# A change to a kernel

A Trainium2 kernel in Tile. Each change is traced through the code before it is run; then its result is given, and at the end why.

## The inputs

From the reference program:

~~~python
D_MODEL = 1024
BATCH = 1
SEQ = 1024
DEPTH = 1
DEC_BATCH = 1
DEC_SEQ = 512
PAST_LEN = 128
A_HEADS = 8
A_HEAD_DIM = 128
A_WIDTH = A_HEADS * A_HEAD_DIM
B_WIDTH = D_MODEL
CONV_WIDTH = 3
CHUNK = 64
EPS = 1e-6
F_MIN = 1e-20
SPLIT_WIDTHS = (A_WIDTH, A_WIDTH, A_WIDTH, A_WIDTH, A_WIDTH, B_WIDTH, B_WIDTH, B_WIDTH, B_WIDTH, D_MODEL, D_MODEL)
PROJ_WIDTH = sum(SPLIT_WIDTHS)
SPLIT_POINTS = tuple(sum(SPLIT_WIDTHS[:j + 1]) for j in range(len(SPLIT_WIDTHS) - 1))
kernel_name = "hgrn2_shortconv_gated_hybrid_encoder"
_drawn_inputs = setup_inputs
def setup_inputs(seed: int = 0) -> dict:
    key = jax.random.key(seed)
    ks = jax.random.split(key, 14)
    f32 = jnp.float32
    nrm = jax.random.normal
    return {
        "x_prompt": nrm(ks[0], (BATCH, SEQ, D_MODEL), f32),
        "x_sample": nrm(ks[1], (DEC_BATCH, DEC_SEQ, D_MODEL), f32),
        "norm_g": 1.0 + 0.05 * nrm(ks[2], (DEPTH, D_MODEL), f32),
        "w_in": nrm(ks[3], (DEPTH, D_MODEL, PROJ_WIDTH), f32) * (D_MODEL ** -0.5),
        "lb_fwd": 1.0 + 0.1 * nrm(ks[4], (DEPTH, A_WIDTH), f32),
        "lb_bwd": 1.0 + 0.1 * nrm(ks[5], (DEPTH, A_WIDTH), f32),
        "hnorm_g": 1.0 + 0.05 * nrm(ks[6], (DEPTH, A_WIDTH), f32),
        "conv_w": nrm(ks[7], (DEPTH, CONV_WIDTH, B_WIDTH), f32) * (CONV_WIDTH ** -0.5),
        "conv_b": 0.02 * nrm(ks[8], (DEPTH, B_WIDTH), f32),
        "w_a": nrm(ks[9], (DEPTH, A_WIDTH, D_MODEL), f32) * (A_WIDTH ** -0.5),
        "w_b": nrm(ks[10], (DEPTH, B_WIDTH, D_MODEL), f32) * (B_WIDTH ** -0.5),
        "w_o": nrm(ks[11], (DEPTH, D_MODEL, D_MODEL), f32) * (D_MODEL ** -0.5),
        "final_g": 1.0 + 0.05 * nrm(ks[12], (D_MODEL,), f32),
    }
def setup_inputs(seed=0):
    import zlib
    import numpy as np
    out = dict(_drawn_inputs(seed))
    spreads = {}
    factors = {'hnorm_g': 3.718, 'conv_b': 8.0}
    for name, (base, spread) in spreads.items():
        noise = np.random.default_rng([zlib.crc32(name.encode()), seed]).standard_normal(out[name].shape)
        drawn = base * np.exp(spread * noise) if base else spread * noise
        out[name] = __import__('jax').numpy.asarray(drawn.astype(out[name].dtype))
    for name, factor in factors.items():
        out[name] = (out[name] * factor).astype(out[name].dtype)
    return out
~~~

## The kernel

This version passes the check below. Parts that the changes do not touch are left out, as marked.

~~~python
from contextlib import ExitStack
from functools import partial
import numpy as np
import concourse.bass as bass
import concourse.tile as tile
from concourse import mybir
from concourse._compat import with_exitstack
F32 = mybir.dt.float32
F32R = mybir.dt.float32r
U8 = mybir.dt.uint8
AF = mybir.ActivationFunctionType
ALU = mybir.AluOpType
PSUM = bass.MemoryType.PSUM
DRAM = bass.MemoryType.DRAM
P = 128
D = 1024
NH = 8
KT = 8
TB = 512
CPB = TB // P
Q32 = 32
EPS = 1e-6
F_MIN = 1e-20
SMALL = (1, 2, 4, 8, 16)
LEVELS = SMALL + (32, 64)
SPLIT = {n: i * NH for i, n in enumerate(("q", "ff", "fb", "i", "za", "cB", "cC", "cx", "zb", "ga", "gb"))}
WARM = 14
PASSES = ((0, 0), (0, 1), (1, 0))
def ap(t, start, dims):
    full = t[:]
    return bass.AP(full.tensor, full.offset + start, [list(full.ap[0]), *[list(d) for d in dims]])
@with_exitstack
def trunk_kernel(ctx: ExitStack, tc: tile.TileContext, xs, w, outs, masks_d, ident_d):
    nc = tc.nc
    V, A, G, T = nc.vector, nc.scalar, nc.gpsimd, nc.tensor
    load = store = nc.sync.dma_start
    const = ctx.enter_context(tc.tile_pool(name="const", bufs=1))
    dram = ctx.enter_context(tc.tile_pool(name="dram", bufs=1, space=DRAM))
# ... lines 39 to 41 left out
    ident = const.tile([P, P], F32, name="ident")
    neghalf = const.tile([P, CPB], F32, name="neghalf")
    V.memset(neghalf, -0.5)
    def split(hi, lo, src):
        A.activation(hi, src, AF.Copy)
        V.tensor_tensor(lo, src, hi.bitcast(F32), op=ALU.subtract)
    def load_split(wp, src, shape, bufs=5):
        raw = wp.tile([P, 1024], F32, name="w_raw", bufs=2)
        hl = [wp.tile([P, 1024], F32R, name=f"w_{s}", bufs=bufs) for s in "hl"]
        load(raw.rearrange("p (a b) -> p a b", a=shape[0]), src)
        split(*hl, raw)
        return [t.rearrange("p (a b) -> p a b", a=shape[0]) for t in hl]
    def block_weights(wp, mat, j, bufs=5):
        return load_split(wp, mat[:, j * P:(j + 1) * P].rearrange("(k p) c -> p k c", p=P), (KT, P), bufs)
    def wide_weights(wp, mat, col, bufs=5):
        return [load_split(wp, mat[k2 * 256:(k2 + 1) * 256, col:col + 512].rearrange("(k p) c -> p k c", p=P), (2, 512), bufs)
                for k2 in range(4)]
    def mm_tokens(out, lhs, parts):
        for k in range(KT):
            for n, (a, b) in enumerate(PASSES):
                T.matmul(out, lhs(k, a), parts[k // 2][b][:, k % 2, :],
                         start=k == 0 and n == 0, stop=k == KT - 1 and n == 2)
    def mm_channels(out, whl, rhs):
        for k in range(KT):
            for n, (a, b) in enumerate(PASSES):
                T.matmul(out, whl[a][:, k, :], rhs(k, b), start=k == 0 and n == 0, stop=k == KT - 1 and n == 2)
    def rsqrt(pool, t, name):
        r = pool.tile(list(t.shape), F32, name=f"rs_{name}")
        G.tensor_tensor(r, t, neghalf[:, :t.shape[-1]], op=ALU.pow)
        return r
    def x_tile(pool, i):
        y = pool.tile([P, D], F32, name="x_sb", bufs=5)
        load(y, x_tiles[i])
        return y
    def normed(pool, i, gain, ahead=()):
        y = ahead.pop(0) if ahead else x_tile(pool, i)
        ss = pool.tile([P, 1], F32, name="ss")
        A.activation(pool.tile([P, D], F32, name="junk", bufs=1), y, AF.Square, scale=D ** -0.5, accum_out=ss)
        V.tensor_scalar_add(ss, ss, EPS)
        r = rsqrt(pool, ss, "x")
        for c in range(0, D, 512):
            V.scalar_tensor_tensor(y[:, c:c + 512], y[:, c:c + 512], r, gain[:, c:c + 512], op0=ALU.mult, op1=ALU.mult)
        return y
    keep = ctx.enter_context(tc.tile_pool(name="keep", bufs=1, reuse_waits="tile"))
    def slot(pool, i):
        return [pool.tile([P, 4, TB], F32R, name=f"s{i}_{x}") for x in "hl"]
    hs_d = dram.tile([P, KT, TB], F32, name="hs_d")
    v_d = dram.tile([12, P, D], F32, name="v_d")
    zg_d = dram.tile([NH, P, 2 * TB], F32, name="zg_d")
    fkq_d = [dram.tile([NH, P, 5, TB], F32, name=f"fkq_d{t}") for t in range(2)]
    def by_block(name):
        p, q = dram.tile([KT, P, 2 * TB], F32, name=f"{name}_p"), dram.tile([KT, P, TB], F32, name=f"{name}_s")
        return [p, q], [p[:, :, 0:TB], p[:, :, TB:2 * TB], q]
    (cz_x, cz_d), (oz_x, oz_d), (pb_x, _), (m_x, _), (ga_x, ga_d), (gb_x, gb_d) = (
        by_block(n) for n in ("cz", "oz", "pb", "m", "sga", "sgb"))
    sg_d = {"ga": ga_d, "gb": gb_d}
    def gate_value(out, z, h):
        A.activation(out, z, AF.Sigmoid)
        V.scalar_tensor_tensor(out, z, hgc[:, h:h + 1], out, op0=ALU.mult, op1=ALU.mult)
    def forget(f, k, raw, d, h):
        A.activation(f, raw, AF.Sigmoid)
        A.activation(k, raw, AF.Sigmoid, scale=-1.0)
        V.tensor_scalar(f, f, omls[d][:, h:h + 1], lbs[d][:, h:h + 1], op0=ALU.mult, op1=ALU.add)
        V.tensor_scalar_max(f, f, F_MIN)
        V.tensor_scalar_mul(k, k, omls[d][:, h:h + 1])
    def conv(out, u, j):
        n = out.shape[-1]
        V.tensor_scalar(out, u[:, 1:1 + n], cw[:, 1, j:j + 1], cb[:, j:j + 1], op0=ALU.mult, op1=ALU.add)
        V.scalar_tensor_tensor(out, u[:, 0:n], cw[:, 0, j:j + 1], out, op0=ALU.mult, op1=ALU.add)
        V.scalar_tensor_tensor(out, u[:, 2:2 + n], cw[:, 2, j:j + 1], out, op0=ALU.mult, op1=ALU.add)
    outer, right, left, order_pe = (ExitStack() for _ in range(4))
    with ExitStack() as st:
        pool = lambda name, **k: st.enter_context(tc.tile_pool(name=name, **k))
        hp = pool("htp", bufs=1, reuse_waits="tile")
        B = {n: slot(keep if i < 2 else hp, i) for i, n in enumerate(("B11", "T2", "T3", "T1", "B21", "T4", "B22"))}
        vst, p0st = ExitStack(), ExitStack()
        wv, pv = (vst.enter_context(tc.tile_pool(name=n, bufs=1)) for n in ("wv", "pv"))
        psv = vst.enter_context(tc.tile_pool(name="psv", bufs=1, space=PSUM))
        p0 = p0st.enter_context(tc.tile_pool(name="p0", bufs=2, side="right"))
        B["B12"] = [pv.tile([P, 4, TB], F32R, name=f"B12_{s}") for s in "hl"]
        def transposed(y, half):
            tp = psv.tile([P, 4, P], F32, name="tp", bufs=4)
            for k in range(4):
                T.transpose(tp[:, k, :], y[:, (4 * half + k) * P:(4 * half + k + 1) * P], ident)
            return tp
        def pure(c):
            for t in range(2):
                y = normed(p0, t * CPB + c, gain, x_ahead)
                for half in range(2):
                    n, cols = f"B{half + 1}{t + 1}", slice(c * P, (c + 1) * P)
                    tp = transposed(y, half)
                    split(*(z[:, :, cols] for z in B[n]), tp)
        def mixed(k):
            t = wp.tile([P, 4, TB], F32, name="w2_raw", bufs=2)
            q = {n: t[:, i, :] for i, n in enumerate(("B11", "B12", "B21", "B22"))}
            for n in q:
                V.tensor_tensor(q[n], B[n][0][:, k, :].bitcast(F32), B[n][1][:, k, :].bitcast(F32), op=ALU.add)
            for n, x, y in (("B11", "B12", "B11"), ("B12", "B22", "B12"), ("B22", "B22", "B11"), ("B21", "B21", "B22")):
                V.tensor_tensor(q[n], q[x], q[y], op=ALU.subtract)
            for n, x in (("T2", "B22"), ("T3", "B12"), ("T1", "B11"), ("T4", "B21")):
                split(*(z[:, k, :] for z in B[n]), q[x])
        def value_weights(col):
            parts = []
            for k in range(0, KT, 2):
                hl = [wv.tile([P, 2, 256], F32R, name=f"v_{s}", bufs=7) for s in "hl"]
                raw = wv.tile([P, 2, 256], F32, name="v_raw", bufs=2)
                c0 = SPLIT["i"] * P + col
                load(raw, w["w_in"][k * P:(k + 2) * P, c0:c0 + 256].rearrange("(k p) c -> p k c", p=P))
                split(*hl, raw)
                parts += [[z[:, i, :] for z in hl] for i in range(2)]
            return parts
        def prompt_values(col, parts, c):
            for t in range(2):
                pp = psv.tile([P, 256], F32, name="pp", bufs=4)
                for k in range(KT):
                    for m, (a, b) in enumerate(PASSES):
                        T.matmul(pp, B[f"B{k // 4 + 1}{t + 1}"][a][:, k % 4, c * P:(c + 1) * P], parts[k][b],
                                 start=k == 0 and m == 0, stop=k == KT - 1 and m == 2)
                s = pv.tile([P, 256], F32, name="st", bufs=2)
                A.copy(s, pp)
                store(v_d[t * CPB + c, :, col:col + 256], s)
        gain = p0.tile([P, D], F32, name="gain", bufs=1)
# ... lines 164 to 166 left out
        idle = p0.tile([P, P], F32, name="idle", bufs=1)
        V.memset(idle, 0.0)
        for n in range(WARM):
            T.matmul(psv.tile([P, 4, P], F32, name="tp", bufs=4)[:, 0, :], idle, idle, start=True, stop=True)
# ... lines 171 to 179 left out
        for c in range(CPB):
            y = normed(p0, 8 + c, gain)
            for half in range(2):
                t = p0.tile([P, 4, P], F32, name="hs")
# ... lines 184 to 187 left out
        for name, src in (("lbb", "lb_bwd"), ("lbf", "lb_fwd")):
            raw = const.tile([P, NH], F32, name=f"raw_{name}")
            load(raw, w[src].rearrange("o (h p) -> p (o h)", p=P))
            e = const.tile([P, NH], F32, name=f"e_{name}")
            V.tensor_tensor(e, raw, raw, op=ALU.subtract)
            A.activation(e, e, AF.Exp)
            r = const.tile([P, NH], F32, name=f"r_{name}")
            V.reciprocal(r, e)
            V.tensor_tensor(r, e, r, op=ALU.mult)
            lb = const.tile([P, NH], F32, name=name)
            V.tensor_tensor(lb, r, r, op=ALU.subtract)
            oml = const.tile([P, NH], F32, name=f"om_{name}")
# ... lines 200 to 202 left out
        hgc = const.tile([P, NH], F32, name="hgc")
        load(hgc, w["hnorm_g"].rearrange("o (h p) -> p (o h)", p=P))
        cw = const.tile([P, 3, NH], F32, name="cw")
        load(cw, w["conv_w"].rearrange("o t (j p) -> p (o t) j", p=P))
        cb = const.tile([P, NH], F32, name="cb")
        load(cb, w["conv_b"].rearrange("o (j p) -> p (o j)", p=P))
        mk_f = const.tile([P, len(SMALL) * Q32], F32, name="mk_f")
        load(mk_f, masks_d)
        mk = const.tile([P, len(SMALL), Q32], U8, name="mk")
# ... lines 212 to 214 left out
        cs = right.enter_context(tc.tile_pool(name="cs", bufs=1, side="right", reuse_waits="tile"))
        wp = st.enter_context(tc.tile_pool(name="wpp", bufs=1, side="right", reuse_waits="tile"))
# ... lines 217 to 225 left out
        def project2(n1, n2, j):
            raw = wp.tile([P, 4, TB], F32, name="w2_raw", bufs=2).rearrange("p (m a) (k c) -> p m (a k) c", m=2, c=P)
# ... lines 228 to 231 left out
            S = cp.tile([P, 4, 4, P], F32, name="w2_S", bufs=1)
            s1, s2, s3, s4 = (S[:, i, :, :] for i in range(4))
            V.tensor_tensor(s1, a21, a22, op=ALU.add)
            V.tensor_tensor(s2, s1, a11, op=ALU.subtract)
            V.tensor_tensor(s3, a11, a21, op=ALU.subtract)
            V.tensor_tensor(s4, a12, s2, op=ALU.subtract)
            def prod(src, b):
                hl = [wp.tile([P, 4, P], F32R, name=f"w2_{s}", bufs=4) for s in "hl"]
                split(*hl, src)
                bank = ps.tile([P, TB], F32, name="pp", bufs=8)
                for k in range(4):
                    for i, (x, y) in enumerate(PASSES):
                        T.matmul(bank, hl[x][:, k, :], B[b][y][:, k, :], start=k == 0 and i == 0, stop=k == 3 and i == 2)
                return bank
            def plus(out, src, b, t):
                p = prod(src, b)
                V.tensor_tensor(out, p, t, op=ALU.add)
                return p
            c11, c12, c21, c22 = (cp.tile([P, TB], F32, name="tmp", bufs=8) for _ in range(4))
            A.copy(c11, prod(a11, "B11"))
            plus(c12, s2, "T2", c11)
            plus(c21, s3, "T3", c12)
            p5 = plus(c22, s1, "T1", c21)
            V.tensor_tensor(c12, p5, c12, op=ALU.add)
            plus(c11, a12, "B21", c11)
            plus(c21, a22, "T4", c21)
            plus(c12, s4, "B22", c12)
            return (c11, c21), (c12, c22)
        for j in range(NH):
            for t, (q, z) in enumerate(project2("q", "za", j)):
                s = cp.tile([P, TB], F32, name="sg", bufs=4)
                A.copy(s, q)
                store(fkq_d[t][j, :, 4, :], s)
                s = cp.tile([P, TB], F32, name="sg", bufs=4)
                gate_value(s, z, j)
                store(zg_d[j, :, t * TB:(t + 1) * TB], s)
            for t, pr in enumerate(project2("ff", "fb", j)):
                for d, z in zip((1, 0), pr):
                    f = cp.tile([P, TB], F32, name="sg", bufs=4)
                    k = cp.tile([P, TB], F32, name="sk", bufs=2)
                    forget(f, k, z, d, j)
                    store(fkq_d[t][j, :, d, :], f)
                    store(fkq_d[t][j, :, 2 + d, :], k)
            cu = cp.tile([P, 2 * TB + 2], F32, name="cu")
            V.memset(ap(cu, 0, [[2 * TB + 1, 2], [1, 1]]), 0.0)
            for t, (x, c) in enumerate(project2("cx", "cC", j)):
                V.tensor_tensor(cu[:, 1 + t * TB:1 + (t + 1) * TB], x, c, op=ALU.mult)
            cv = cp.tile([P, 2 * TB], F32, name="cv")
            conv(cv, cu, j)
            for t, (b, z) in enumerate(project2("cB", "zb", j)):
                o = cv[:, t * TB:(t + 1) * TB]
                V.tensor_tensor(o, b, o, op=ALU.mult)
                s = cp.tile([P, TB], F32, name="sg", bufs=4)
                A.activation(s, z, AF.Sigmoid)
                V.tensor_tensor(s, z, s, op=ALU.mult)
                V.tensor_tensor(o, o, s, op=ALU.mult)
                store(cz_d[t][j], o)
            if j == NH - 1:
                ahead = [cs.tile([P, TB], F32, name="sg", bufs=2) for _ in range(2)]
                ahead += [cs.tile([P, TB + 2], F32, name=n)[:, 0:TB] for n in ("cu", "cv")]
                for i, t in enumerate(ahead):
                    col = SPLIT[("q", "ff")[i // 2]] * P
                    load(t.rearrange("p (k c) -> p k c", c=P),
                         w["w_in"][i % 2 * 512:i % 2 * 512 + 512, col:col + P].rearrange("(k p) c -> p k c", p=P))
            for t, pr in enumerate(project2("ga", "gb", j)):
                for g, z in zip(("ga", "gb"), pr):
                    s = cp.tile([P, TB], F32, name="sg", bufs=4)
                    A.activation(s, z, AF.Sigmoid)
                    store(sg_d[g][t][j], s)
    opened = lambda stack, name, **k: stack.enter_context(tc.tile_pool(name=name, reuse_waits="tile", **k))
    with outer:
        cp = cs
        wp = opened(outer, "wps", bufs=1)
        ps_p = opened(outer, "psa", bufs=1, space=PSUM)
        gp = opened(left, "gs", bufs=1)
        ps = opened(left, "psg", bufs=1, space=PSUM)
        order_pe.enter_context(tc.manual_schedule(engines={T.engine}))
        def gtile(name, shape, bufs=1):
            return gp.tile([P, *shape], F32, name=name, bufs=bufs)
        def bank(name, bufs, shape=(CPB, P)):
            return ps.tile([P, *shape], F32, name=name, bufs=bufs)
        class Group:
            def __init__(self, h, blocks):
                self.h, self.tbs, self.n = h, blocks, len(blocks) * CPB
                self.done = []
        class Block:
            def __init__(self, group, b):
                self.g, self.b, self.tb = group, b, group.tbs[b]
                self.F, self.K, self.q = gtile("F", [2, TB], 3), gtile("K", [2, TB], 3), gtile("q", [TB], 3)
        def loaded(group, b):
            k = Block(group, b)
            src = fkq_d[k.tb][group.h]
            load(k.F, src[:, 0:2, :])
            load(k.K, src[:, 2:4, :])
            load(k.q, src[:, 4, :])
            return k
        def decays(k):
            F, K, q = k.F, k.K, k.q
            k.Q = Q = gtile("Q", [2, TB], 3)
            V.scalar_tensor_tensor(Q, ap(q, 0, [[0, 2], [1, TB]]), float(P) ** -0.5, F, op0=ALU.mult, op1=ALU.mult)
            k.kd = gtile("kd", [TB], 2)
            V.tensor_tensor(k.kd, K[:, 0, :], K[:, 1, :], op=ALU.add)
            Ts = [(F, TB)]
            while Ts[-1][1] > CPB:
                t, m = Ts[-1]
                tn = gtile(f"T{TB * 2 // m}", [2, m // 2], 1 if m // 2 > CPB else 4)
                G.tensor_tensor(tn, ap(t, 0, [[m, 2], [2, m // 2]]), ap(t, 1, [[m, 2], [2, m // 2]]), op=ALU.mult)
                Ts.append((tn, m // 2))
            k.total = Ts[-1][0]
            k.cats = []
            for hs, (t, m) in zip(LEVELS, Ts):
                nb = TB // (2 * hs)
                cat = gtile("cat", [2, TB], 8)
# ... lines 345 to 348 left out
                A.copy(ap(cat, TB, [[2 * hs, nb], [hs, 2], [1, hs]]), qall)
                V.tensor_tensor(kall, kall, ap(t, m + 1, [[2, nb], [-m - 1, 2], [0, hs]]), op=ALU.mult)
                V.tensor_tensor(qall, qall, ap(t, 1, [[2, nb], [m - 1, 2], [0, hs]]), op=ALU.mult)
        def score_products(k, levels):
            pairs = [(k.kd, k.q)] + [(c[:, 0, :], c[:, 1, :]) for c in k.cats[:6]]
            for li in levels:
                if li % 4 == 0:
                    k.sc.append(bank("sc", 2, (4, CPB, Q32)))
                kk, qq = pairs[li]
                for c in range(CPB):
                    for s in range(4):
                        o = c * P + s * Q32
                        t = c * P + (s ^ 1) * Q32 if li == 6 else o
                        T.matmul(k.sc[-1][s * Q32:(s + 1) * Q32, li % 4, c, :], kk[:, o:o + Q32], qq[:, t:t + Q32],
                                 start=True, stop=True)
        def near_scores(k):
            k.sc = []
            score_products(k, range(4))
            k.near = near = gtile("near", [CPB, Q32])
            A.activation(near, k.sc[0][:, 0, :, :], AF.Copy, scale=float(P) ** -0.5)
            for li in range(1, 4):
                pick(k, li)
        def pick(k, li):
            V.copy_predicated(k.near, mk[:, li - 1, :].unsqueeze(1).to_broadcast([P, CPB, Q32]),
                              k.sc[li // 4][:, li % 4, :, :])
        def scores(k):
            score_products(k, range(4, 7))
            for li in range(4, 6):
                pick(k, li)
            k.pt = pt = gtile("pt", [CPB, P], 3)
            for s in range(4):
                r, x = slice(s * Q32, (s + 1) * Q32), slice((s ^ 1) * Q32, ((s ^ 1) + 1) * Q32)
                A.copy(pt[r, :, x], k.sc[1][r, 2, :, :])
                A.copy(pt[r, :, r], k.near[r, :, :])
            far_scores(k)
        def far_scores(k):
            sc = bank("sc", 2, (CPB, 64))
            kk, qq = k.cats[6][:, 0, :], k.cats[6][:, 1, :]
            for c in range(CPB):
                for s in range(2):
                    o, t = c * P + s * 64, c * P + (1 - s) * 64
                    T.matmul(sc[s * 64:(s + 1) * 64, c, :], kk[:, o:o + 64], qq[:, t:t + 64], start=True, stop=True)
            for s in range(2):
                A.copy(k.pt[s * 64:(s + 1) * 64, :, (1 - s) * 64:(2 - s) * 64], sc[s * 64:(s + 1) * 64, :, :])
        def chunks_for(k, d):
            cs = [c for c in range(CPB) if (k.b * CPB + c < k.g.n - 1 if d else k.b * CPB + c > 0)]
            return cs, slice(cs[0], cs[-1] + 1)
        def transpose_keys(k):
            k.kT = []
            for d in (1, 0):
                cs, span = chunks_for(k, d)
                p = bank("u", 2)
                for c in cs:
                    T.transpose(p[:, c, :], k.K[:, d, c * P:(c + 1) * P], ident)
                kT = gtile("kT", [CPB, P], 2)
                A.copy(kT[:, span, :], p[:, span, :])
                k.kT.append(kT)
        def contributions(k):
            g = k.g
            if k.b == 0:
                g.us = gtile(f"us{g.n}", [2, g.n, P])
            for d, kT in zip((1, 0), k.kT):
                cs, span = chunks_for(k, d)
                p = bank("u", 2)
                for c in cs:
                    T.matmul(p[:, c, :], kT[:, c, :], g.v[:, k.b * CPB + c, :], start=True, stop=True)
                A.copy(g.us[:, d, k.b * CPB + span.start:k.b * CPB + span.stop, :], p[:, span, :])
            g.done.append(k)
        def states(g):
            us = g.us
            for d, cs in ((1, range(1, g.n - 1)), (0, range(g.n - 2, 0, -1))):
                for c in cs:
                    t = g.done[c // CPB].total[:, d, c % CPB:c % CPB + 1]
                    V.scalar_tensor_tensor(us[:, d, c, :], us[:, d, c + (1 - 2 * d), :], t, us[:, d, c, :],
                                           op0=ALU.mult, op1=ALU.add)
        def outputs(g, b):
            for k in g.done[b:b + 1]:
                p = bank("o", 1)
                for c in range(CPB):
                    n = k.b * CPB + c
                    cols = slice(c * P, (c + 1) * P)
                    mms = [(k.pt[:, c, :], g.v[:, n, :])]
                    if n > 0:
                        mms.append((k.Q[:, 1, cols], g.us[:, 1, n - 1, :]))
                    if n < g.n - 1:
                        mms.append((k.Q[:, 0, cols], g.us[:, 0, n + 1, :]))
                    for m, (l, r) in enumerate(mms):
                        T.matmul(p[:, c, :], l, r, start=m == 0, stop=m == len(mms) - 1)
                k.oz = oz = gtile("oz", [CPB, P], 3)
                ss = gtile("sso", [CPB], 2)
                for c in range(CPB):
                    A.activation(oz[:, c, :], p[:, c, :], AF.Square, accum_out=ss[:, c:c + 1])
                V.tensor_scalar(ss, ss, 1.0 / P, EPS, op0=ALU.mult, op1=ALU.add)
                r = rsqrt(gp, ss, "o")
                for c in range(CPB):
                    A.activation(oz[:, c, :], p[:, c, :], AF.Copy, scale=r[:, c:c + 1])
        def finish(g):
            for k in g.done:
                p = bank("u", 2)
                for c in range(CPB):
                    T.transpose(p[:, c, :], k.oz[:, c, :], ident)
                V.tensor_tensor(k.oz, p, g.zg[:, k.b * TB:(k.b + 1) * TB].rearrange("p (c t) -> p c t", c=CPB), op=ALU.mult)
                store(oz_d[k.tb][g.h], k.oz.rearrange("p c t -> p (c t)"))
        hT = [slot(keep, i) for i in range(2)]
        with tc.high_priority():
            for k in range(KT // 2):
                hl = [z[:, 2 * (k % 2):2 * (k % 2) + 2, :] for z in hT[k // 2]]
                raw = hl[1].bitcast(F32)
                load(raw, hs_d[:, 2 * k:2 * k + 2, :])
                split(*hl, raw)
        sample = {}
        def wide(half):
            def prepare():
                return wide_weights(wp, w["w_in"], SPLIT["i"] * P + half * 512, 4)
            def multiply(parts):
                for c in range(CPB):
                    pp = ps_p.tile([P, TB], F32, name="pp", bufs=3)
                    mm_tokens(pp, lambda k, a: hT[k // 4][a][:, k % 4, c * P:(c + 1) * P], parts)
                    s = cp.tile([P, TB], F32, name="sg", bufs=2)
                    A.copy(s, pp)
                    store(v_d[8 + c, :, half * 512:(half + 1) * 512], s)
            return prepare, multiply
        def narrow(name, h):
            def prepare():
                if h == 0 and name in ("q", "ff"):
                    hl = [wp.tile([P, 1024], F32R, name=f"w_{s}", bufs=4) for s in "hl"]
                    for i, t in enumerate(ahead[2 * int(name == "ff"):][:2]):
                        split(*(z[:, i * TB:(i + 1) * TB] for z in hl), t)
                    return [z.rearrange("p (k c) -> p k c", c=P) for z in hl]
                return block_weights(wp, w["w_in"], SPLIT[name] + h, 4)
            def multiply(whl):
                pp = ps_p.tile([P, TB], F32, name="pp", bufs=3)
                mm_channels(pp, whl, lambda k, b: hT[k // 4][b][:, k % 4, :])
                use(name, h, pp)
            return prepare, multiply
        def use(name, h, pp):
            if name == "q":
                g = Group(h, (2,))
                sample[h] = Block(g, 0)
                A.copy(sample[h].q, pp)
            elif name in ("ff", "fb"):
                d, k = int(name == "ff"), sample[h]
                forget(k.F[:, d, :], k.K[:, d, :], pp, d, h)
            elif name == "za":
                g = sample[h].g
                g.zg = gtile("zg", [TB], 2)
                gate_value(g.zg, pp, h)
            elif name == "cx":
                sample["cu"] = cu = cp.tile([P, TB + 2], F32, name="cu")
                V.memset(ap(cu, 0, [[TB + 1, 2], [1, 1]]), 0.0)
                A.copy(cu[:, 1:1 + TB], pp)
            elif name == "cC":
                cu = sample["cu"]
                V.tensor_tensor(cu[:, 1:1 + TB], pp, cu[:, 1:1 + TB], op=ALU.mult)
                sample["cv"] = cv = cp.tile([P, TB + 2], F32, name="cv")[:, 0:TB]
                conv(cv, cu, h)
            elif name == "cB":
                V.tensor_tensor(sample["cv"], pp, sample["cv"], op=ALU.mult)
            else:
                s = cp.tile([P, TB], F32, name="sg", bufs=2)
                A.activation(s, pp, AF.Sigmoid)
                if name == "zb":
                    cv = sample["cv"]
                    V.tensor_tensor(s, pp, s, op=ALU.mult)
                    V.tensor_tensor(cv, cv, s, op=ALU.mult)
                    store(cz_d[2][h], cv)
                else:
                    store(sg_d[name][2][h], s)
        later = [wide(1)] + [narrow(n, h) for h in range(NH) for n in ("cx", "cC", "cB", "zb", "gb")]
        later += [narrow("ga", h) for h in range(NH)]
# ... lines 519 to 523 left out
        AHEAD = 3
        def prepare(n):
            while todo and len(ready) < n:
                p, m = todo.pop(0)
                ready.append((m, p()))
        def unit():
            prepare(AHEAD + 1)
            if ready:
                m, x = ready.pop(0)
                m(x)
        def prompt_group(h):
            return Group(h, (0, 1))
        def values(g):
            g.v = gtile(f"v{g.n}", [g.n, P])
            src = v_d[0:8] if g.n == 8 else v_d[8:12]
            load(g.v, src[:, :, g.h * P:(g.h + 1) * P].rearrange("c p e -> p c e"))
        order = []
        groups = [prompt_group(h) for h in range(NH)]
        for h in range(NH):
            order += [(groups[h], 0), (groups[h], 1), (None, h)]
        with tc.high_priority():
            prepare(2)
        nxt = loaded(*order[0])
        unit()
        prev, to_output, to_finish = None, None, None
        for i in range(len(order) + 1):
            cur = None
            if i < len(order):
                cur = nxt if order[i][0] else sample[order[i][1]]
                if i + 1 < len(order) and order[i + 1][0]:
                    nxt = loaded(*order[i + 1])
            if prev:
                near_scores(prev)
                transpose_keys(prev)
            if cur:
                decays(cur)
                if cur.b == 0:
                    values(cur.g)
                    if cur.g.n == 8:
                        cur.g.zg = gtile("zgp", [2 * TB])
                        load(cur.g.zg, zg_d[cur.g.h])
            unit()
            if prev:
# ... lines 567 to 575 left out
            unit()
            to_finish, to_output = to_output, None
            if prev and len(prev.g.done) == len(prev.g.tbs):
                to_output = prev.g
                states(prev.g)
            prev = cur
        unit()
        outputs(to_output, 0)
        if to_finish:
            finish(to_finish)
        unit()
        finish(to_output)
        left.close()
        qp, io = opened(outer, "qp", bufs=1), opened(outer, "io", bufs=4)
        ps = opened(outer, "psc", bufs=1, space=PSUM)
        def operands(O, names, rows):
            def step(k):
                r = [(None, None)] * 2
                for half in range(2):
                    if half == 1 or any(n not in ("B21", "B22") for n in names):
                        t = io.tile([P, 2, TB], F32, name="io")
                        load(t.rearrange("p a b -> p (a b)"), rows(4 * half + k))
                        r[half] = t[:, 0, :], t[:, 1, :]
                (b11, b12), (b21, b22) = r
                def part(n, src):
                    if n in names:
                        split(*(z[:, k, :] for z in O[n]), src)
                def minus(out, x, y, *users):
                    if any(n in names for n in users):
                        V.tensor_tensor(out, x, y, op=ALU.subtract)
                part("B11", b11)
                part("B21", b21)
                part("B22", b22)
                minus(b11, b12, b11, "T1", "T2", "T4")
                part("T1", b11)
                minus(b12, b22, b12, "T3")
                part("T3", b12)
                minus(b22, b22, b11, "T2", "T4")
                part("T2", b22)
                minus(b21, b21, b22, "T4")
                part("T4", b21)
            return [partial(step, k) for k in range(4)]
        def act_parts(src, *slots):
            res = []
            for k in range(KT):
                hl = [z[:, k % 4, :] for z in slots[k // 4]]
                raw = hl[1].bitcast(F32)
                load(raw, src[k])
                split(*hl, raw)
                res.append(hl)
            return res
        def raw_block(src):
            raw = wp.tile([P, 1024], F32, name="w_raw", bufs=2)
            load(raw.rearrange("p (k c) -> p k c", c=P), src)
            return raw
        def products(O, srcs, use, early=False):
            raws = [raw_block(x) for x in srcs(0)]
            i = 0
            while raws:
                raws = two_blocks(O, *raws, partial(use, i), early, partial(srcs, i + 1))
                i += 1
        def two_blocks(O, a1, a2, use, early, later):
            S = wk.tile([P, 2, 1024], F32, name="S")
            halves = lambda t: (t[:, 0:TB], t[:, TB:2 * TB])
            (a11, a12), (a21, a22), (s1, s2), (s3, s4) = (halves(t) for t in (a1, a2, S[:, 0, :], S[:, 1, :]))
            def parts(src):
                hl = [wp.tile([P, 1024], F32R, name=f"w_{x}", bufs=4) for x in "hl"]
                split(*(z[:, 0:src.shape[-1]] for z in hl), src)
                return hl
            def prod(hl, half, n):
                bank = ps.tile([P, TB], F32, name="pw", bufs=4)
                for k in range(4):
                    for i, (x, y) in enumerate(PASSES):
                        c = half * TB + k * P
                        T.matmul(bank, hl[x][:, c:c + P], O[n][y][:, k, :], start=k == 0 and i == 0, stop=k == 3 and i == 2)
                return bank
            def plus(out, p, t):
                V.tensor_tensor(out, p, t, op=ALU.add)
            c11, c12, c21 = (wk.tile([P, TB], F32, name="c", bufs=6) for _ in range(3))
            first = parts(a1)
            A.copy(c11, prod(first, 0, "B11"))
            if early:
                use(0, 0, c11, prod(first, 1, "B21"))
            V.tensor_tensor(s1, a21, a22, op=ALU.add)
            V.tensor_tensor(s2, s1, a11, op=ALU.subtract)
            s12 = parts(S[:, 0, :])
            plus(c12, prod(s12, 1, "T2"), c11)
            V.tensor_tensor(s3, a11, a21, op=ALU.subtract)
            V.tensor_tensor(s4, a12, s2, op=ALU.subtract)
            s34, last = parts(S[:, 1, :]), parts(a22)
            raws = [raw_block(x) for x in later()]
            plus(c21, prod(s34, 0, "T3"), c12)
            p5 = prod(s12, 0, "T1")
            plus(c12, p5, c12)
            use(1, 1, c21, p5)
            if not early:
                use(0, 0, c11, prod(first, 1, "B21"))
            use(1, 0, c21, prod(last, 0, "T4"))
            use(0, 1, c12, prod(s34, 1, "B22"))
            return raws
        def plain(whl, act):
            pp = ps_p.tile([P, TB], F32, name="pp", bufs=3)
            mm_channels(pp, whl, lambda k, b: act[k][b])
            return pp
        def weights_ahead(name, steps):
            whl = [block_weights(wp, w[name], j, 4) for j in range(3)]
            yield None
            for j in range(NH):
                if j + 3 < NH:
                    whl.append(block_weights(wp, w[name], j + 3, 4))
                yield j, whl.pop(0)
                if j % 2 == 0 and steps:
                    steps.pop(0)()
        def branch_b_sample(blocks, act):
            for j, whl in blocks:
                s = io.tile([P, TB], F32, name="io")
                load(s, gb_x[1][j])
                V.tensor_tensor(s, plain(whl, act), s, op=ALU.mult)
                store(pb_x[1][j], s)
        def branch_b_prompt(O):
            s = {}
            def srcs(i):
                js = range(2 * i, min(2 * i + 2, NH))
                for j in js:
                    yield w["w_b"][:, j * P:(j + 1) * P].rearrange("(k p) c -> p k c", p=P)
                for j in js:
                    s[j] = io.tile([P, 2, TB], F32, name="io")
                    load(s[j].rearrange("p a b -> p (a b)"), gb_x[0][j])
            def use(i, m, t, c, more):
                m += 2 * i
                u = wk.tile([P, TB], F32, name="sum", bufs=2)
                V.tensor_tensor(u, more, c, op=ALU.add)
                V.tensor_tensor(s[m][:, t, :], u, s[m][:, t, :], op=ALU.mult)
                if m % 2 != t:
                    store(pb_x[0][m], s[m].rearrange("p a b -> p (a b)"))
            products(O, srcs, use)
        def branch_a(blocks, x, acts):
            n = len(acts)
            for j, whl in blocks:
                if n == 1:
                    both = io.tile([P, 2, TB], F32, name="io")
                    s, s2 = both[:, 0, :], both[:, 1, :]
                else:
                    s, s2 = (io.tile([P, n * TB], F32, name="io") for _ in range(2))
                load(s, ga_x[x][j])
                load(s2, pb_x[x][j])
                for t in range(n):
                    cols = slice(t * TB, (t + 1) * TB)
                    V.tensor_tensor(s[:, cols], plain(whl, acts[t]), s[:, cols], op=ALU.mult)
                V.tensor_tensor(s, s, s2, op=ALU.add)
                store(m_x[x][j], s)
        def output(O):
            xt, ss = {}, {}
            def srcs(i):
                ns = range(2 * i, min(2 * i + 2, 12))
                for n in ns:
                    yield (m_x[0] if n < 8 else m_x[1])[:, :, n % 8 * P:(n % 8 + 1) * P].rearrange("k p c -> p k c")
                for n in ns:
                    xt[n], ss[n] = io.tile([P, 2, TB], F32, name="io"), wk.tile([P, 2], F32, name="ssf", bufs=4)
                    load(xt[n].rearrange("p a b -> p (a b)"), x_tiles[n])
            def use(i, m, h, c, more):
                n = 2 * i + m
                x = xt[n][:, h, :]
                V.tensor_tensor(x, c, x, op=ALU.add)
                V.tensor_tensor(x, more, x, op=ALU.add)
                A.activation(ps.tile([P, TB], F32, name="junk"), x, AF.Square, scale=D ** -0.5, accum_out=ss[n][:, h:h + 1])
                if m != h:
                    V.tensor_scalar(ss[n][:, 0:1], ss[n][:, 0:1], ss[n][:, 1:2], EPS, op0=ALU.add, op1=ALU.add)
                    r = rsqrt(wk, ss[n][:, 0:1], "y")
                    for h in range(2):
                        x, cols = xt[n][:, h, :], slice(h * TB, (h + 1) * TB)
                        V.scalar_tensor_tensor(x, x, r, fg[:, cols], op0=ALU.mult, op1=ALU.mult)
                        store(o_tiles[n][:, cols], x)
            products(O, srcs, use, early=True)
        rows = lambda k: cz_x[0][k]
        O = {n: slot(qp, i) for i, n in ((2, "T1"), (3, "T2"), (4, "T4"))}
        act = act_parts(cz_x[1], slot(qp, 5), slot(qp, 6))
        steps = operands(O, tuple(O), rows)
        while todo or ready:
            unit()
            if steps:
                steps.pop(0)()
        order_pe.close()
        right.close()
        O |= {"B11": slot(keep, 0), "T3": slot(keep, 1)}
        blocks = weights_ahead("w_b", steps + operands(O, ("B11", "T3"), rows))
        next(blocks)
        branch_b_sample(blocks, act)
        O |= {"B21": slot(qp, 5), "B22": slot(qp, 6)}
        for step in operands(O, ("B21", "B22"), rows):
            step()
        stage = ExitStack()
        wk = opened(stage, "wk", bufs=1, side="right")
        branch_b_prompt(O)
        stage.close()
        xp = opened(stage, "xp", bufs=1, side="right")
        rows = lambda k: w["w_o"][k * P:(k + 1) * P, :]
        steps = []
        blocks = weights_ahead("w_a", steps)
        next(blocks)
        acts = [act_parts(oz_d[0], slot(keep, 0), slot(qp, 3)), act_parts(oz_d[1], slot(keep, 1), slot(qp, 2))]
        O = {"T4": slot(qp, 4), "T1": slot(qp, 5), "T2": slot(qp, 6)}
        steps += operands(O, tuple(O), rows)
        branch_a(blocks, 0, acts)
        steps = []
        blocks = weights_ahead("w_a", steps)
        next(blocks)
        acts = [act_parts(oz_d[2], slot(xp, 7), slot(xp, 8))]
        O |= {"B11": slot(keep, 0), "T3": slot(keep, 1), "B21": slot(qp, 3), "B22": slot(qp, 2)}
        steps += operands(O, ("B11", "T3", "B21", "B22"), rows)
        branch_a(blocks, 1, acts)
        stage.close()
        wk = opened(stage, "wk2", bufs=1, side="right")
        fg = wk.tile([P, D], F32, name="fg")
        load(fg, w["final_g"].to_broadcast([P, D]))
        output(O)
        stage.close()
def _masks():
    s, t = np.arange(P)[:, None] % Q32, np.arange(Q32)[None, :]
    return np.concatenate(
        [((s // (2 * h) == t // (2 * h)) & (s // h != t // h)).astype(np.float32) for h in SMALL], axis=1)
def kernel(**inputs):
    import concourse.bacc as bacc
    from concourse.bass_utils import run_bass_kernel_spmd
    nc = bacc.Bacc("TRN2", target_bir_lowering=False, num_devices=1)
    arrays, aps = {}, {}
    def put(name, a):
        a = np.ascontiguousarray(a)
        arrays[f"in_{name}"] = a
        aps[name] = nc.dram_tensor(f"in_{name}", a.shape, mybir.dt.from_np(a.dtype), kind="ExternalInput").ap()
    for name, a in inputs.items():
        a = np.asarray(a)
        if name in ("x_prompt", "x_sample", "w_in", "w_a", "w_b", "w_o"):
            a = a.reshape(a.shape[1:])
        elif name == "final_g":
            a = a.reshape(1, -1)
        put(name, a)
    put("masks", _masks())
    put("ident", np.eye(P, dtype=np.float32))
    outs = [nc.dram_tensor(f"out_{i}", s, F32, kind="ExternalOutput").ap() for i, s in enumerate(((1024, D), (512, D)))]
    with tile.TileContext(nc) as tc:
        trunk_kernel(tc, (aps["x_prompt"], aps["x_sample"]), aps, outs, aps["masks"], aps["ident"])
    r = run_bass_kernel_spmd(nc, [arrays], core_ids=[0])
    return tuple(r.results[0][f"out_{i}"].reshape(1, -1, D) for i in range(2))
~~~

## The check

Each version is built for the chip and then run in the instruction-level simulator with its race detector on. The run must end, and the outputs must be finite and agree with the reference within bounds. A version can fail by a data race, a semaphore race, a deadlock, NaN or inf, wrong values, a read of memory that it has not written, or a refusal by the build. The simulator fills memory that was never written with NaN and refuses most reads of bytes that still belong to an earlier tile. Tile gives a tile its slot at its first write; tiles of one tag take their slots in the order in which the code first writes them, while other ready work may be reordered; a deadlock over slots is found when the kernel is built.

## Change 1, to the kernel above

~~~diff
--- before.py
+++ after.py
@@ -586,7 +586,7 @@
         unit()
         finish(to_output)
         left.close()
-        qp, io = opened(outer, "qp", bufs=1), opened(outer, "io", bufs=4)
+        qp, io = opened(outer, "qp", bufs=1), opened(outer, "io", bufs=8)
         ps = opened(outer, "psc", bufs=1, space=PSUM)
         def operands(O, names, rows):
             def step(k):
@@ -628,11 +628,11 @@
             raw = wp.tile([P, 1024], F32, name="w_raw", bufs=2)
             load(raw.rearrange("p (k c) -> p k c", c=P), src)
             return raw
-        def products(O, srcs, use, early=False):
+        def products(O, srcs, use):
             raws = [raw_block(x) for x in srcs(0)]
             i = 0
             while raws:
-                raws = two_blocks(O, *raws, partial(use, i), early, partial(srcs, i + 1))
+                raws = two_blocks(O, *raws, partial(use, i), i > 0, partial(srcs, i + 1))
                 i += 1
         def two_blocks(O, a1, a2, use, early, later):
             S = wk.tile([P, 2, 1024], F32, name="S")
@@ -668,9 +668,9 @@
             p5 = prod(s12, 0, "T1")
             plus(c12, p5, c12)
             use(1, 1, c21, p5)
+            use(1, 0, c21, prod(last, 0, "T4"))
             if not early:
                 use(0, 0, c11, prod(first, 1, "B21"))
-            use(1, 0, c21, prod(last, 0, "T4"))
             use(0, 1, c12, prod(s34, 1, "B22"))
             return raws
         def plain(whl, act):
@@ -692,40 +692,53 @@
                 load(s, gb_x[1][j])
                 V.tensor_tensor(s, plain(whl, act), s, op=ALU.mult)
                 store(pb_x[1][j], s)
-        def branch_b_prompt(O):
+        def branch_prompt(name, O, finish_block, pb=None):
             s = {}
             def srcs(i):
                 js = range(2 * i, min(2 * i + 2, NH))
                 for j in js:
-                    yield w["w_b"][:, j * P:(j + 1) * P].rearrange("(k p) c -> p k c", p=P)
+                    yield w[name][:, j * P:(j + 1) * P].rearrange("(k p) c -> p k c", p=P)
                 for j in js:
                     s[j] = io.tile([P, 2, TB], F32, name="io")
-                    load(s[j].rearrange("p a b -> p (a b)"), gb_x[0][j])
+                    load(s[j].rearrange("p a b -> p (a b)"), (gb_x if name == "w_b" else ga_x)[0][j])
+                    if name == "w_a":
+                        pb[j] = io.tile([P, 2, TB], F32, name="io")
+                        load(pb[j].rearrange("p a b -> p (a b)"), pb_x[0][j])
             def use(i, m, t, c, more):
                 m += 2 * i
                 u = wk.tile([P, TB], F32, name="sum", bufs=2)
                 V.tensor_tensor(u, more, c, op=ALU.add)
-                V.tensor_tensor(s[m][:, t, :], u, s[m][:, t, :], op=ALU.mult)
-                if m % 2 != t:
-                    store(pb_x[0][m], s[m].rearrange("p a b -> p (a b)"))
+                finish_block(m, t, s[m], u)
             products(O, srcs, use)
-        def branch_a(blocks, x, acts):
-            n = len(acts)
+        def branch_b_prompt(O):
+            left_of = {}
+            def block(m, t, s, u):
+                V.tensor_tensor(s[:, t, :], u, s[:, t, :], op=ALU.mult)
+                left_of[m] = left_of.get(m, 0) + 1
+                if left_of[m] == 2:
+                    store(pb_x[0][m], s.rearrange("p a b -> p (a b)"))
+            branch_prompt("w_b", O, block)
+        def branch_a_prompt(O):
+            pb = {}
+            def block(m, t, s, u):
+                V.tensor_tensor(u, u, s[:, t, :], op=ALU.mult)
+                V.tensor_tensor(s[:, t, :], u, pb[m][:, t, :], op=ALU.add)
+                left_of[m] = left_of.get(m, 0) + 1
+                if left_of[m] == 2:
+                    store(m_x[0][m], s.rearrange("p a b -> p (a b)"))
+            left_of = {}
+            branch_prompt("w_a", O, block, pb)
+        def branch_a_sample(blocks, act):
             for j, whl in blocks:
-                if n == 1:
-                    both = io.tile([P, 2, TB], F32, name="io")
-                    s, s2 = both[:, 0, :], both[:, 1, :]
-                else:
-                    s, s2 = (io.tile([P, n * TB], F32, name="io") for _ in range(2))
-                load(s, ga_x[x][j])
-                load(s2, pb_x[x][j])
-                for t in range(n):
-                    cols = slice(t * TB, (t + 1) * TB)
-                    V.tensor_tensor(s[:, cols], plain(whl, acts[t]), s[:, cols], op=ALU.mult)
+                both = io.tile([P, 2, TB], F32, name="io")
+                s, s2 = both[:, 0, :], both[:, 1, :]
+                load(s, ga_x[1][j])
+                load(s2, pb_x[1][j])
+                V.tensor_tensor(s, plain(whl, act), s, op=ALU.mult)
                 V.tensor_tensor(s, s, s2, op=ALU.add)
-                store(m_x[x][j], s)
+                store(m_x[1][j], s)
         def output(O):
-            xt, ss = {}, {}
+            xt, ss, halves = {}, {}, {}
             def srcs(i):
                 ns = range(2 * i, min(2 * i + 2, 12))
                 for n in ns:
@@ -739,57 +752,55 @@
                 V.tensor_tensor(x, c, x, op=ALU.add)
                 V.tensor_tensor(x, more, x, op=ALU.add)
                 A.activation(ps.tile([P, TB], F32, name="junk"), x, AF.Square, scale=D ** -0.5, accum_out=ss[n][:, h:h + 1])
-                if m != h:
+                halves[n] = halves.get(n, 0) + 1
+                if halves[n] == 2:
                     V.tensor_scalar(ss[n][:, 0:1], ss[n][:, 0:1], ss[n][:, 1:2], EPS, op0=ALU.add, op1=ALU.add)
                     r = rsqrt(wk, ss[n][:, 0:1], "y")
                     for h in range(2):
                         x, cols = xt[n][:, h, :], slice(h * TB, (h + 1) * TB)
                         V.scalar_tensor_tensor(x, x, r, fg[:, cols], op0=ALU.mult, op1=ALU.mult)
                         store(o_tiles[n][:, cols], x)
-            products(O, srcs, use, early=True)
+            products(O, srcs, use)
+        FIRST, LAST = ("B11", "T1", "T2", "T3", "T4"), ("B21", "B22")
+        wk = None
+        def first_operands(slots, rows):
+            O = dict(zip(FIRST, slots))
+            return O, operands(O, FIRST, rows)
+        def last_operands(O, slots, rows):
+            O |= dict(zip(LAST, slots))
+            for step in operands(O, LAST, rows):
+                step()
+        at = {i: (keep if i < 2 else qp, i) for i in range(7)}
+        take = lambda *ns: [slot(*at[n]) for n in ns]
         rows = lambda k: cz_x[0][k]
-        O = {n: slot(qp, i) for i, n in ((2, "T1"), (3, "T2"), (4, "T4"))}
-        act = act_parts(cz_x[1], slot(qp, 5), slot(qp, 6))
-        steps = operands(O, tuple(O), rows)
+        O, steps = first_operands(take(2, 3, 4, 5, 6), rows)
         while todo or ready:
             unit()
             if steps:
                 steps.pop(0)()
         order_pe.close()
         right.close()
-        O |= {"B11": slot(keep, 0), "T3": slot(keep, 1)}
-        blocks = weights_ahead("w_b", steps + operands(O, ("B11", "T3"), rows))
+        wk = opened(outer, "wk", bufs=1, side="right")
+        fg = wk.tile([P, D], F32, name="fg")
+        load(fg, w["final_g"].to_broadcast([P, D]))
+        last_operands(O, take(0, 1), rows)
+        branch_b_prompt(O)
+        rows = lambda k: oz_x[0][k]
+        act = act_parts(cz_x[1], *take(2, 4))
+        O, steps = first_operands(take(5, 3, 6, 0, 1), rows)
+        blocks = weights_ahead("w_b", steps)
         next(blocks)
         branch_b_sample(blocks, act)
-        O |= {"B21": slot(qp, 5), "B22": slot(qp, 6)}
-        for step in operands(O, ("B21", "B22"), rows):
-            step()
-        stage = ExitStack()
-        wk = opened(stage, "wk", bufs=1, side="right")
-        branch_b_prompt(O)
-        stage.close()
-        xp = opened(stage, "xp", bufs=1, side="right")
+        last_operands(O, take(2, 4), rows)
+        branch_a_prompt(O)
         rows = lambda k: w["w_o"][k * P:(k + 1) * P, :]
-        steps = []
+        act = act_parts(oz_x[1], *take(5, 6))
+        O, steps = first_operands(take(0, 1, 2, 3, 4), rows)
         blocks = weights_ahead("w_a", steps)
         next(blocks)
-        acts = [act_parts(oz_d[0], slot(keep, 0), slot(qp, 3)), act_parts(oz_d[1], slot(keep, 1), slot(qp, 2))]
-        O = {"T4": slot(qp, 4), "T1": slot(qp, 5), "T2": slot(qp, 6)}
-        steps += operands(O, tuple(O), rows)
-        branch_a(blocks, 0, acts)
-        steps = []
-        blocks = weights_ahead("w_a", steps)
-        next(blocks)
-        acts = [act_parts(oz_d[2], slot(xp, 7), slot(xp, 8))]
-        O |= {"B11": slot(keep, 0), "T3": slot(keep, 1), "B21": slot(qp, 3), "B22": slot(qp, 2)}
-        steps += operands(O, ("B11", "T3", "B21", "B22"), rows)
-        branch_a(blocks, 1, acts)
-        stage.close()
-        wk = opened(stage, "wk2", bufs=1, side="right")
-        fg = wk.tile([P, D], F32, name="fg")
-        load(fg, w["final_g"].to_broadcast([P, D]))
+        branch_a_sample(blocks, act)
+        last_operands(O, take(5, 6), rows)
         output(O)
-        stage.close()
 def _masks():
     s, t = np.arange(P)[:, None] % Q32, np.arange(Q32)[None, :]
     return np.concatenate(
@@ -797,7 +808,7 @@
 def kernel(**inputs):
     import concourse.bacc as bacc
     from concourse.bass_utils import run_bass_kernel_spmd
-    nc = bacc.Bacc("TRN2", target_bir_lowering=False, num_devices=1)
+    nc = bacc.Bacc("TRN2", target_bir_lowering=False, num_devices=1, dynamic_dma_scratch_size=2048)
     arrays, aps = {}, {}
     def put(name, a):
         a = np.ascontiguousarray(a)
~~~

### Trace

1. The diff, in order.
   - `io` goes from `bufs=4` to `bufs=8`.
   - `products` loses its `early` argument and passes `i > 0`.
   - `two_blocks` moves `use(1, 0, ...)` with "T4" ahead of the non-early `use(0, 0, ...)`; tags "pw", "c" and "w_h"/"w_l" are involved.
   - `branch_prompt` serves both "w_b" and "w_a"; in the "w_a" case `pb[j]` is a second "io" tile per block.
   - `branch_a_sample` replaces `branch_a` and runs on the sample only.
   - `output` counts halves in place of `m != h`.
   - `first_operands`, `last_operands`, `at` and `take` reassign slots 0 to 6 of `keep` and `qp`.
   - The tail is reordered, `xp` disappears, and one `wk` pool with `fg` stays open to the end.
   - `dynamic_dma_scratch_size=2048` is set.

2. Space, in bytes per partition, after `right.close()`.
   - `keep`: 2 slots x 2 x 8192 = 32768. `qp`: 5 slots x 16384 = 81920. `io`: 8 x 4096 = 32768.
   - `wps`: "w_raw" 8192 plus two tags x 4 x 4096 = 32768, so 40960.
   - `wk`: S 8192, c 12288, sum 4096, fg 4096, ssf 4 x 32, rs_y 32, so 28832.
   - The sum is 217248. The printed `const` tiles (ident 512, mk_f 640, mk 160, and about fifteen tiles of 32 to 96) add roughly 2 KiB, so about 219300.
   - The Trainium skill gives 224 KiB active on trn2 less the DMA-descriptor scratch. With 16 KiB of scratch the limit would be about 212,800, which is exceeded. With 2048 it is about 227,200, leaving about 8 KB.
   - The total therefore rests on the scratch argument, which the diff supplies. A few `const` lines are left out, but tiles of their printed kind do not fill 8 KB.

3. Is the small scratch used by anything? The Trainium skill says the carveout holds SWDGE descriptor rings, for DMAs issued from GpSimd. `load = store = nc.sync.dma_start`, and `G` appears in print only with `tensor_tensor`. No printed DMA needs the rings.

4. Space before `right.close()`: `cs` holds two "sg" of 2048 and "cu" and "cv" of 2056 as printed for this phase. 32768 + 81920 + 32768 + 40960 + about 8.3 KB is far below the limit. PSUM: psa "pp" 3 banks, psc "pw" 4 and "junk" 1, so 8 of 8.

5. `two_blocks`, trip i = 0, early False.
   - The products run B11, T2, T3, T1, T4, B21, B22 over four "pw" banks. T4 takes the bank of B11, which `A.copy(c11, ...)` has read. B21 takes T2's, read by `plus(c12, ...)`. B22 takes T3's, read by `plus(c21, ...)`.
   - `p5` in bank 4 is read by `plus(c12, p5, c12)` and `use(1, 1, c21, p5)`.
   - Trip 1, early True: B11, B21, T2, T3, T1, T4, B22. T1 takes the bank of B11, T4 that of B21, which `use(0, 0, ...)` has read, and B22 takes T2's. Each reader precedes the next writer in the code, so no cycle forms.

6. Does the moved `use(1, 0)` alter a value? `c21` is read by (1,1) and (1,0) and is not rewritten by either: `branch_prompt` writes `u`, and `output` writes `x`. `c11` is read by `plus(c12, ...)` and `use(0, 0)` only. The values are unchanged.

7. Weight tags in `two_blocks`: first, s12, s34 and last are four pairs in four slots. `first` is read late only in trip 0; its last reader still precedes trip 1's `first = parts(a1)`. "w_raw" has two slots, and `later()` follows every read of a1 and a2, the last being `parts(a22)`.

8. "io" in `branch_a_prompt`: `srcs(0)` writes s0, pb0, s1, pb1. `later()` in trip 0 writes four more, so all eight slots are held. Trip 1's `later()` needs trip 0's four, whose readers are the multiply, the add and `store(m_x[0][m], ...)`, all written in trip 0. The same holds in trip 2. In trip 3 `srcs(4)` has an empty range, yields nothing, and the loop ends. With four slots this would have blocked; with eight it does not.

9. Half counts, trip 0: (1,1), (1,0), (0,0), (0,1). Block 1 stores at its second visit and block 0 at its second. Trip 1: (0,0), (1,1), (1,0), (0,1). Each m gets exactly two visits, so `left_of[m] == 2` and `halves[n] == 2` fire once, after both halves. In `output` both `ss` columns are written by then. "ssf" has 4 slots for two trips of 2. `branch_a_prompt` binds `left_of` before its call.

10. `operands` with FIRST: `part("B11", b11)` precedes `minus(b11, b12, b11)`. T3 takes b22 - b12 before b22 changes, T2 follows, and T4 uses the new b22. That is the same algebra as when the names were done in separate calls. With LAST only half 1 is loaded, and no `minus` has a user in LAST, so the None operands are never touched.

11. Slots by stage.
   - Prompt b: B11..T4 on 2,3,4,5,6, then B21,B22 on 0,1. The latter wait for `hT`, whose units are all emitted by the end of the `while` loop.
   - Sample b: act on 2,4, formerly B11 and T2, read up to the end of `branch_b_prompt`. The new FIRST on 5,3,6,0,1 replaces T3,T1,T4,B21,B22, all likewise finished.
   - Then B21,B22 on 2,4 after `branch_b_sample`.
   - Sample a: act on 5,6, formerly B11 and T2; FIRST on 0,1,2,3,4; LAST on 5,6 after `branch_a_sample`.
   - No stage gives one slot two live owners, and every new first write follows the old owner's last reader.

12. Do all steps run? `weights_ahead` pops at j = 0, 2, 4, 6, four pops for four steps, and j = 6 resumes when j = 7 is requested. That closes the two later stages.

13. The first stage formerly passed leftover steps on; now `while todo or ready` must turn at least four times. `wide(0)`, 32 narrow units and `later`'s 49 suggest 82, though building `todo` is left out. Printed calls are 1, then 25 trips x 2, then 2, so 53. The left-out block may hold another `unit()` per trip: 78, with four remaining, still just enough. Two more would drain it and leave B11 unwritten. The printed lines leave 29.

14. DRAM sources: `branch_a_prompt` reads `pb_x[0]`, written by `branch_b_prompt`, and `ga_x[0]`, written in the first phase. `branch_a_sample` reads `pb_x[1]`, written by `branch_b_sample`. `output` reads both `m_x` after all stores. `oz_x[0][k]` is [P, 1024], as `rows` requires, and `oz_x[1]` is the tile formerly named `oz_d[2]`.

15. Values: branch a on the prompt now has the seven-product form already used for b and the output, with the same three-pass splitting. `u * s + pb` equals the old formula. Rounding grows a little through the extra additions, in fp32. Operands are legal: GpSimd touches only SBUF, and each VectorE add or multiply has at most one PSUM input.

16. Weighing: no certain fault appears. The riskiest new access is the T4 and B11 operand read in `branch_b_prompt`, which needs the four steps to have run; the printed unit count closes it. Space is closed by the smaller scratch. The likeliest result is a pass, with a build refusal over scratch or space and the dropped steps as the remaining doubts.

Verdict before the run: it passes the check (chance of passing: 77 in 100).

### Result

The version passed the check.

## Why change 1 passed

A near version deadlocked:

~~~text
DeadlockException: Deadlock detected!
Tile s5_l_18830 (needed by I-18833, InstDMACopy from kernel.py::623) is waiting for a slot of tag 's5_l' (without tag= or offset=, a tile's tag is its name) of pool 'qp' (bufs=1); all of that tag's slots are held by s5_l_17844.
Tile s6_l_18832 (needed by I-18845, InstDMACopy from kernel.py::623) is waiting for a slot of tag 's6_l' (without tag= or offset=, a tile's tag is its name) of pool 'qp' (bufs=1); all of that tag's slots are held by s6_l_17848.
[cut]
~~~

From that version to this one:

~~~diff
--- before.py
+++ after.py
@@ -587,5 +587,5 @@
         finish(to_output)
         left.close()
-        qp, io = opened(outer, "qp", bufs=1), opened(outer, "io", bufs=4)
+        qp, io = opened(outer, "qp", bufs=1), opened(outer, "io", bufs=8)
         ps = opened(outer, "psc", bufs=1, space=PSUM)
         def operands(O, names, rows):
@@ -693,5 +693,5 @@
                 V.tensor_tensor(s, plain(whl, act), s, op=ALU.mult)
                 store(pb_x[1][j], s)
-        def branch_prompt(name, O, finish_block):
+        def branch_prompt(name, O, finish_block, pb=None):
             s = {}
             def srcs(i):
@@ -702,4 +702,7 @@
                     s[j] = io.tile([P, 2, TB], F32, name="io")
                     load(s[j].rearrange("p a b -> p (a b)"), (gb_x if name == "w_b" else ga_x)[0][j])
+                    if name == "w_a":
+                        pb[j] = io.tile([P, 2, TB], F32, name="io")
+                        load(pb[j].rearrange("p a b -> p (a b)"), pb_x[0][j])
             def use(i, m, t, c, more):
                 m += 2 * i
@@ -719,15 +722,11 @@
             pb = {}
             def block(m, t, s, u):
-                if m not in pb:
-                    pb[m] = io.tile([P, 2, TB], F32, name="io")
-                    load(pb[m].rearrange("p a b -> p (a b)"), pb_x[0][m])
-                    left_of[m] = 0
                 V.tensor_tensor(u, u, s[:, t, :], op=ALU.mult)
                 V.tensor_tensor(s[:, t, :], u, pb[m][:, t, :], op=ALU.add)
-                left_of[m] += 1
+                left_of[m] = left_of.get(m, 0) + 1
                 if left_of[m] == 2:
                     store(m_x[0][m], s.rearrange("p a b -> p (a b)"))
             left_of = {}
-            branch_prompt("w_a", O, block)
+            branch_prompt("w_a", O, block, pb)
         def branch_a_sample(blocks, act):
             for j, whl in blocks:
@@ -810,5 +809,5 @@
     import concourse.bacc as bacc
     from concourse.bass_utils import run_bass_kernel_spmd
-    nc = bacc.Bacc("TRN2", target_bir_lowering=False, num_devices=1)
+    nc = bacc.Bacc("TRN2", target_bir_lowering=False, num_devices=1, dynamic_dma_scratch_size=2048)
     arrays, aps = {}, {}
     def put(name, a):
~~~

The version holds because a block gets all its "io" tiles before the next pair asks for any. `srcs(0)` in the "w_a" case writes s0, pb0, s1, pb1. Trip 0's `later()` writes the next four, so all eight slots are filled. The uses that follow write no new "io" tile: they end in `store(m_x[0][m], ...)`, which frees them.

The near version had `bufs=4` and took `pb[m] = io.tile(...)` inside `block`, at a block's first visit. `srcs(0)` held s0 and s1; `later()`, ahead of every use in trip 0, held s2 and s3. `use(1, 1, ...)` then needed a fifth slot for pb[1]. Since s0 and s1 wait for their own `pb`, nothing frees.

The printed message shows only the consequence. Slots 5 and 6 hold B11 and T2 of that prompt stage, from `take(5, 3, 6, 0, 1)`. `act_parts(oz_x[1], *take(5, 6))` waits for them at `load(raw, src[k])`. The "io" pair is likely in the cut part.

The rule that slots come at first write, in code order within a tag, comes from the check. The larger `io` fits because of `dynamic_dma_scratch_size=2048`: the printed pools come to 217248 bytes, above the 212992 left by the 16 KiB scratch that the Trainium skill gives.

On a chip. No chip run of this version is shown, and a pass in the simulator leaves that open.

The trace in hindsight. The forecast was right. Step 8 decided it, by walking the "io" tiles pair by pair; step 2 rightly ties the larger pool to the scratch argument. Step 13's "Two more would drain it and leave B11 unwritten" holds if it means two more `unit()` per trip, since the calls then pass 82; read as two more calls it is false, since 82 units less 80 calls leave two turns, so k = 0 and 1 would be written and k = 2 and 3 not. Its 78 is also one too many if the left-out `unit()` stands under the printed `if prev:`, which is false in the first trip: 24 more calls make 77 and leave five. Step 8's "With four slots this would have blocked" is unsupported: with `pb` taken in `srcs`, trip 0's uses need no further slot, so the printed code shows a wait, not a cycle (not run). Step 13 guessed at left-out `unit()` calls, and step 2 at unprinted `const` lines; the pass settles both. Step 16 named the unit count as the riskiest place, while the near version failed over "io" slots.

To carry over. When a prefetch such as `later()` takes tiles of a tag ahead of their consumers, count whether a consumer must still take another tile of that tag before it can release its own.
